# A change to a kernel

A Trainium2 kernel in Tile for eight cores. Each change is traced through the code before it is run; then its result is given, and at the end why.

## The inputs

From the reference program:

~~~python
D_MODEL = 2048
BATCH = 1
SEQ = 256
DEPTH = 1
MIX_W = D_MODEL
DN_HEADS = 8
DN_HEAD_DIM = MIX_W // (2 * DN_HEADS)
DN_W = DN_HEADS * DN_HEAD_DIM
SB_HEADS = 8
SB_HEAD_DIM = MIX_W // (2 * SB_HEADS)
SB_W = SB_HEADS * SB_HEAD_DIM
CONV_K = 4
DN_CHUNK = 64
SB_BLOCK = 128
D_FF = ((8 * D_MODEL // 3 + 255) // 256) * 256
PLE_DIM = 256
RMS_EPS = 1e-6
L2_EPS = 1e-6
IN_SIZES = (DN_W, DN_W, DN_W, DN_W, DN_HEADS, DN_HEADS, SB_W, SB_W, SB_W)
IN_COLS = sum(IN_SIZES)
IN_SPLITS = tuple(int(s) for s in np.cumsum(IN_SIZES)[:-1])
kernel_name = "hybrid_deltanet_stickbreaking_macaron_block"
_drawn_inputs = setup_float32
def setup_float32(seed: int = 0) -> dict:
    key = jax.random.key(0)
    ks = jax.random.split(key, 24)
    f32 = jnp.float32
    nrm = lambda k, shape, fan_in: jax.random.normal(k, shape, f32) * (fan_in ** -0.5)
    gain = lambda k, shape: 1.0 + 0.02 * jax.random.normal(k, shape, f32)
    dt = jnp.exp(jax.random.uniform(ks[20], (DEPTH, DN_HEADS), f32, np.log(1e-3), np.log(1e-1)))
    return {
        "x": jax.random.normal(ks[0], (BATCH, SEQ, D_MODEL), f32),
        "p": jax.random.normal(ks[1], (DEPTH, BATCH, SEQ, PLE_DIM), f32),
        "ffn1_norm": gain(ks[2], (DEPTH, D_MODEL)),
        "ffn1_w_gu": nrm(ks[3], (DEPTH, D_MODEL, 2 * D_FF), D_MODEL),
        "ffn1_w_down": nrm(ks[4], (DEPTH, D_FF, D_MODEL), D_FF),
        "mix_norm": gain(ks[5], (DEPTH, D_MODEL)),
        "w_in": nrm(ks[6], (DEPTH, D_MODEL, IN_COLS), D_MODEL),
        "dn_conv": nrm(ks[7], (DEPTH, CONV_K, 3 * DN_W), CONV_K),
        "dn_a_log": jnp.log(jax.random.uniform(ks[8], (DEPTH, DN_HEADS), f32, 1.0, 16.0)),
        "dn_dt_bias": dt + jnp.log(-jnp.expm1(-dt)),
        "dn_out_norm": gain(ks[9], (DEPTH, DN_HEAD_DIM)),
        "w_out": nrm(ks[10], (DEPTH, MIX_W, D_MODEL), MIX_W),
        "ffn2_norm": gain(ks[11], (DEPTH, D_MODEL)),
        "ffn2_w_gu": nrm(ks[12], (DEPTH, D_MODEL, 2 * D_FF), D_MODEL),
        "ffn2_w_down": nrm(ks[13], (DEPTH, D_FF, D_MODEL), D_FF),
        "ple_norm": gain(ks[14], (DEPTH, D_MODEL)),
        "ple_w_gate": nrm(ks[15], (DEPTH, D_MODEL, D_MODEL), D_MODEL),
        "ple_w_proj": nrm(ks[16], (DEPTH, PLE_DIM, D_MODEL), PLE_DIM),
        "final_norm": gain(ks[17], (D_MODEL,)),
    }
def setup_float32(seed=0):
    import zlib
    import numpy as np
    out = dict(_drawn_inputs(seed))
    spreads = {}
    factors = {'ffn1_norm': 6.215,
     'mix_norm': 3.966,
     'dn_out_norm': 22.244,
     'ffn2_norm': 22.129,
     'ple_norm': 200.0,
     'final_norm': 22.538,
     'ple_w_gate': 30.872,
     'p': 8.0,
     'ple_w_proj': 8.0}
    for name, (base, spread) in spreads.items():
        noise = np.random.default_rng([zlib.crc32(name.encode()), seed]).standard_normal(out[name].shape)
        drawn = base * np.exp(spread * noise) if base else spread * noise
        out[name] = __import__('jax').numpy.asarray(drawn.astype(out[name].dtype))
    for name, factor in factors.items():
        out[name] = (out[name] * factor).astype(out[name].dtype)
    return out
def setup_inputs():
    return {k: jnp.asarray(v).astype(jnp.bfloat16) for k, v in setup_float32(0).items()}
~~~

## The kernel

This version passes the check below.

~~~python
import contextlib
import ml_dtypes
import numpy as np
from concourse import bass, mybir
BF = mybir.dt.bfloat16
HF = mybir.dt.float16
F32 = mybir.dt.float32
OP = mybir.AluOpType
AF = mybir.ActivationFunctionType
ALL8 = ("core_a", "core_b", "hbm")
GROUPS = [list(range(8))]
D = 2048
FF = 704
UO = FF + 64
NEG = -1.0e30
PAY = 129
ASC = 2.0 ** -4
OSC = 2.0 ** -4
FSC = 2.0 ** -8
NSC = (2.0 ** -2, 2.0 ** -6, 2.0 ** -11)
B = {"T4": 4, "RX": 2, "F2": 3, "S1": 5, "SH": 10, "H2": 5, "HH": 26}
def input_shard_spec():
    return {
        "ffn1_w_down": (None, ALL8, None),
        "ffn2_w_down": (None, ALL8, None),
        "mix_norm": (None, ALL8),
        "ffn2_norm": (None, ALL8),
        "ple_norm": (None, ALL8),
        "w_out": (None, None, ALL8),
        "ple_w_gate": (None, None, ALL8),
        "ple_w_proj": (None, None, ALL8),
        "final_norm": (ALL8,),
    }
def _constants():
    i = np.arange(128)
    p, f = i[:, None], i[None, :]
    c = {}
    c["ident"] = (p == f)
    c["triu"] = (p <= f)
    c["ntril"] = -1.0 * (p >= f)
    c["nones"] = -np.ones((128, 128))
    c["negL"] = np.where(p > f, 0.0, NEG)
    c["negU"] = np.where(p < f, 0.0, NEG)
    c["negUi"] = np.where(p <= f, 0.0, NEG)
    c["mU"] = (p < f)
    prev = 1
    for b in (2, 8, 32, 128):
        c["m%d" % b] = -1.0 * (((p // b) == (f // b)) & ((p // prev) != (f // prev)))
        prev = b
    names = list(c)
    return names, np.concatenate([c[n].astype(np.float32) for n in names], axis=1)
class Ev:
    def __init__(self):
        self.t = None
class Order:
    SEM = 0.2
    def __init__(self):
        self.now = self.end = 0.0
        self.free = {}
        self.ready = {}
        self.ev = {}
        self.q = []
        self.hi = False
    def e(self, name):
        return self.ev.setdefault(name, Ev())
    def set(self, name, t=None):
        self.e(name).t = max(self.now, self.end) if t is None else t
    def span(self, eng, dur, at=None):
        t = max(self.now if at is None else at, self.free.get(eng, 0.0)) + dur
        self.free[eng] = t
        return t
    def op(self, eng, fn, args, kw):
        aps = [a for a in (*args, *kw.values()) if hasattr(a, "free_size")]
        if not aps:
            return
        o, reads = aps[0], aps[1:]
        n = 1
        for d in o.shape[1:]:
            n *= d
        if eng == "pe":
            dur = 0.07 * n / 128 * (4 if reads[0].dtype == F32 else 1)
            dur = max(dur, 0.03)
        elif eng == "act":
            dur = 0.1 + 0.00083 * n
        elif eng == "dve":
            slow = fn in ("tensor_tensor", "scalar_tensor_tensor") or any(".PSUM" in str(a.space) or "PS" in str(a.space) for a in reads)
            dur = 0.065 + (0.00105 if slow else 0.00053) * n
        else:
            dur = 0.5
        t0 = self.now
        for a in reads:
            w = self.ready.get(a.tensor.name)
            if w:
                t0 = max(t0, w[0] + (0.0 if w[1] == eng else self.SEM))
        t = self.span(eng, dur, t0)
        for a in [o] + [kw[k] for k in ("accum_out",) if kw.get(k) is not None]:
            self.ready[a.tensor.name] = (t, eng)
        self.end = max(self.end, t)
    def coll(self, rcv, late=0.5):
        go = max(self.now + 0.9, self.free.get("pool", 0.0) + 0.3)
        t = self.span("dma", 1.5, go) + late
        self.free["pool"] = go
        self.ready[rcv.tensor.name if hasattr(rcv, "tensor") else rcv[:].tensor.name] = (t, "pool")
        return t - self.now
    def add(self, gen, late=0.0):
        self.q.append([0.0, late, gen, None])
    def run(self):
        while self.q:
            best = None
            for it in self.q:
                if it[3] is not None:
                    if it[3].t is None:
                        continue
                    it[0] = max(it[0], it[3].t)
                    it[3] = None
                if best is None or it[0] + it[1] < best[0] + best[1]:
                    best = it
            assert best is not None, "stuck"
            self.now = best[0]
            self.end = 0.0
            try:
                y = next(best[2])
            except StopIteration:
                self.q.remove(best)
                continue
            best[0] = max(self.now, self.end)
            if isinstance(y, str):
                best[3] = self.e(y)
            elif y is not None:
                best[0] = max(best[0], self.now + y)
class Eng:
    def __init__(self, order, real, name):
        self._o, self._r, self._n = order, real, name
    def __getattr__(self, fn):
        real = getattr(self._r, fn)
        def call(*a, **k):
            r = real(*a, **k)
            self._o.op(self._n, fn, a, k)
            return r
        return call
def kernel(tc, ins, outs):
    with contextlib.ExitStack() as st:
        _body(tc, ins, outs[0], st)
def _body(tc, ins, out, st):
    nc = tc.nc
    O = Order()
    V, S, G, T = (Eng(O, e, n) for e, n in ((nc.vector, "dve"), (nc.scalar, "act"), (nc.gpsimd, "pool"), (nc.tensor, "pe")))
    names, cdata = _constants()
    cdram = nc.inline_tensor(cdata.astype(ml_dtypes.bfloat16), name="kconst")
    pid = nc.sync.partition_id()
    ppid = nc.gpsimd.partition_id()
    pool = st.enter_context(tc.sbuf_pool(name="sb", bufs=1))
    wk = st.enter_context(tc.sbuf_pool(name="wk", bufs=2))
    pp = st.enter_context(tc.psum_pool(name="ps", bufs=8))
    ET = mybir.EngineType
    st.enter_context(tc.manual_schedule(engines={ET.SP, ET.PE, ET.Activation, ET.DVE}))
    SYNC = mybir.DependencyInfo(mybir.DependencyClass.Sync, mybir.DependencyReason.DATA)
    def psum():
        return pp.tile([128, 512], F32, tag="ps", name="ps")
    def s1(n="s1"):
        return wk.tile([128, 256], F32, tag="S1", bufs=B["S1"], name=n)
    def sh(n="sh", dt=F32):
        return wk.tile([128, 128], dt, tag="SH", bufs=B["SH"], name=n)
    def h2(n="h2"):
        return wk.tile([128, 2, 128], HF, tag="H2", bufs=B["H2"], name=n)
    def hh(n="hh"):
        return wk.tile([128, 128], HF, tag="HH", bufs=B["HH"], name=n)
    def f2(n="f2"):
        return wk.tile([128, 512], F32, tag="F2", bufs=B["F2"], name=n)
    def col(n):
        return wk.tile([128, 1], F32, tag="c_" + n, name=n)
    def flat(ap):
        return ap.rearrange("p c f -> p (c f)")
    S.preload_act_table_set("natural_log_exp_and_others")
    ident_bf = pool.tile([128, 128], BF, name="ident_bf")
    cst = pool.tile([128, len(names) * 128], F32, name="cst")
    x_sb = pool.tile([128, 2, D], BF, tag="X8", name="x_sb")
    xTa = pool.tile([128, 2, 16, 128], HF, tag="XT", name="xTa")
    xs = pool.tile([128, 2, 256], BF, tag="xs", name="xs")
    wi = pool.tile([128, 16, 6, 128], BF, name="wi")
    wv = pool.tile([128, 16, 130], BF, name="wv")
    hT = [pool.tile([128, 2, 128], F32, name="hT%d" % h) for h in range(2)]
    eps6 = pool.tile([128, 1], F32, name="eps6")
    V.memset(eps6[:], 1e-6)
    ones_bf = pool.tile([128, 128], BF, name="ones_bf")
    V.memset(ones_bf[:], 1.0)
    mhalf = pool.tile([128, 1], F32, name="mhalf")
    V.memset(mhalf[:], -0.5)
    n1r = pool.tile([16, 128], BF, name="n1r")
    n1 = pool.tile([128, 16], F32, name="n1")
    rows = pool.tile([32, 128], BF, name="rows")
    V.memset(rows[:], 0.0)
    rowsT = pool.tile([128, 32], F32, name="rowsT")
    hp = pool.tile([128, 2], BF, name="hp")
    wpj = pool.tile([128, 2, 256], BF, name="wpj")
    fbc = pool.tile([128, 256], BF, name="fbc")
    pre = pool.tile([128, 3, 260], HF, name="pre")
    V.memset(pre[:, :, 0:3], 0.0)
    kT = pool.tile([128, 2, 128], HF, name="kT")
    qT = pool.tile([128, 2, 128], HF, name="qT")
    skT = pool.tile([128, 2, 128], HF, name="skT")
    sqT = pool.tile([128, 2, 128], HF, name="sqT")
    sv = pool.tile([128, 2, 128], HF, name="sv")
    state = pool.tile([128, 128], HF, name="state")
    diag = pool.tile([128, 3, 4, 128], BF, name="diag")
    ident_h = pool.tile([128, 128], HF, name="ident_h")
    ident_s = pool.tile([128, 128], HF, name="ident_s")
    nws = pool.tile([128, 3, 2], F32, name="nws")
    hpf = pool.tile([128, 2], F32, name="hpf")
    nA = pool.tile([128, 1], F32, name="nA")
    triuA = pool.tile([128, 128], F32, name="triuA")
    pph = pool.tile([128, 2, 256], F32, name="pph")
    W = {}
    def C(n):
        k = names.index(n)
        return cst[:, k * 128:(k + 1) * 128]
    epsn = {}
    for sc in NSC + (FSC, 1.0):
        t = pool.tile([128, 1], F32, name="epsn%d" % len(epsn))
        V.memset(t[:], 1e-6 * sc * sc)
        epsn[sc] = t
    def rstd_col(src, sc, nm):
        r = col(nm)
        S.activation(r[:], src, AF.Ln, scale=sc * sc / D, bias=epsn[sc][:])
        S.activation(r[:], r[:], AF.Exp, scale=-0.5)
        return r
    def bcast_col(c, nm):
        ps = psum()
        T.matmul(ps[:, 0:128], c.to_broadcast([128, 128]), C("ident"), start=True, stop=True)
        r = sh(nm)
        S.copy(r[:], ps[:, 0:128])
        return r
    hist = []
    def ld(o, i, us, lag=None, ev=None):
        d = nc.sync.dma_start(out=o, in_=i)
        if lag and len(hist) >= lag:
            tc.add_manual_dep(d.ins, hist[-lag][0].ins.name, SYNC, reason="bounded dma queue")
            O.now = max(O.now, hist[-lag][1])
        t = O.span("dma", us, O.now + 1.3) + 1.5
        if us >= 0.5:
            hist.append((d, t))
        if ev:
            O.set(ev, t)
        yield 0.4
    def ldp(o, i):
        nc.gpsimd.dma_start(out=o, in_=i)
        O.span("pool", 1.0)
    xr = ins["x"][0].rearrange("(t p) d -> p t d", p=128)
    win = ins["w_in"][0].rearrange("(a p) n -> p a n", p=128)
    def loads():
        yield from ld(ident_bf[:], cdram[:, 0:128], 0.1)
        yield from ld(x_sb[:, 0], xr[:, 0], 1.6)
        yield from ld(n1r[:], ins["ffn1_norm"][0].rearrange("(a p) -> a p", p=128), 0.1, ev="x0")
        for j, n in enumerate(("mix_norm", "ffn2_norm", "ple_norm")):
            ldp(rows[2 * j:2 * j + 2, :], ins[n][0].rearrange("(c p) -> c p", p=128))
        for c in range(3):
            ldp(rows[6 + 4 * c:10 + 4 * c, :], ins["dn_conv"][0][:, bass.ds(ppid * 128 + c * 1024, 128)])
        ldp(rows[18:19, :], ins["dn_out_norm"][0:1, :])
        ldp(hp[:, 0:1], ins["dn_a_log"][0:1, bass.ds(ppid, 1)].to_broadcast([128, 1]))
        ldp(hp[:, 1:2], ins["dn_dt_bias"][0:1, bass.ds(ppid, 1)].to_broadcast([128, 1]))
        W["gu1"] = []
        wg = ins["ffn1_w_gu"][0].rearrange("(a p) n -> p a n", p=128)
        for i in range(4):
            t = pool.tile([128, 4, UO + FF], BF, tag="w1_%d" % i, name="w1_1_%d" % i)
            W["gu1"].append(t)
            for o in range(2):
                yield from ld(t[:, :, o * UO:o * UO + FF], wg[:, 4 * i:4 * i + 4, bass.ds(pid * FF + o * 8 * FF, FF)], 2.185,
                              ev="gu1_%d" % i if o else None)
            if i == 0:
                yield from ld(x_sb[:, 1], xr[:, 1], 1.6, ev="x1")
        cb = W["cb"] = wk.tile([128, len(names) * 128], BF, tag="T4", bufs=B["T4"], name="cb")
        yield from ld(cb[:], cdram[:], 1.2, ev="cst")
        W["dn1"] = []
        wd = ins["ffn1_w_down"][0]
        for q in range(4):
            t = pool.tile([128, 6, 512], BF, tag="w2_%d" % q, name="w2_1_%d" % q)
            V.memset(t[64:128, 5], 0.0)
            W["dn1"].append(t)
            yield from ld(t[:, 0:5], wd[0:640, q * 512:(q + 1) * 512].rearrange("(a p) n -> p a n", p=128), 1.986)
            yield from ld(t[0:64, 5], wd[640:704, q * 512:(q + 1) * 512], 0.2, ev="dn1_%d" % q)
            if q == 0:
                yield from ld(xs[:], xr[:, :, bass.ds(pid * 256, 256)], 0.4, ev="small")
        offs = [0, 1024, 2048, 3072, 4112, 5136]
        def wib(c):
            for hh in range(4):
                yield from ld(wi[:, 4 * hh:4 * hh + 4, c], win[:, 4 * hh:4 * hh + 4, bass.ds(pid * 128 + offs[c], 128)], 0.728, lag=4,
                              ev="wi%d" % c if hh == 3 else None)
        with nc.allow_non_contiguous_dma(reason="two columns of w_in"):
            yield from ld(wv[:, :, 128:129], win[:, :, bass.ds(pid + 4096, 1)], 0.9, lag=4)
            yield from ld(wv[:, :, 129:130], win[:, :, bass.ds(pid + 4104, 1)], 0.9, lag=4)
        for hh in range(4):
            yield from ld(wv[:, 4 * hh:4 * hh + 4, 0:128], win[:, 4 * hh:4 * hh + 4, bass.ds(pid * 128 + 6160, 128)], 0.728, lag=4,
                          ev="wv" if hh == 3 else None)
        yield from wib(1)
        yield from wib(0)
        for c in (2, 3, 5, 4):
            yield from wib(c)
        yield "gu1done"
        wo = W["wo"] = pool.tile([128, 16, 256], BF, tag="XT", name="wo")
        for hh in range(4):
            yield from ld(wo[:, 4 * hh:4 * hh + 4], ins["w_out"][0].rearrange("(a p) n -> p a n", p=128)[:, 4 * hh:4 * hh + 4], 0.8, lag=4,
                          ev="wo" if hh == 3 else None)
        wg = ins["ffn2_w_gu"][0].rearrange("(a p) n -> p a n", p=128)
        W["gu2"] = []
        for i in range(4):
            t = pool.tile([128, 4, UO + FF], BF, tag="w1_%d" % i, name="w1_2_%d" % i)
            W["gu2"].append(t)
            for o in range(2):
                for hh in range(4):
                    yield from ld(t[:, hh, o * UO:o * UO + FF], wg[:, 4 * i + hh, bass.ds(pid * FF + o * 8 * FF, FF)], 0.55, lag=4,
                                  ev="gu2_%d" % i if o and hh == 3 else None)
        yield "res"
        p_sb = W["p_sb"] = pool.tile([128, 2, 256], BF, tag="xs", name="p_sb")
        yield from ld(p_sb[:], ins["p"][0, 0].rearrange("(t p) d -> p t d", p=128), 0.4)
        yield from ld(wpj[:], ins["ple_w_proj"][0].rearrange("(a p) n -> p a n", p=128), 0.4)
        yield from ld(fbc[:], ins["final_norm"][:].rearrange("(o n) -> o n", o=1).to_broadcast([128, 256]), 0.2, ev="wp")
        yield "dn1done"
        W["dn2"] = []
        wd = ins["ffn2_w_down"][0]
        for q in range(4):
            t = pool.tile([128, 6, 512], BF, tag="w2_%d" % q, name="w2_2_%d" % q)
            V.memset(t[64:128, 5], 0.0)
            W["dn2"].append(t)
            yield from ld(t[:, 0:2], wd[0:256, q * 512:(q + 1) * 512].rearrange("(a p) n -> p a n", p=128), 0.8, lag=4)
            yield from ld(t[:, 2:5], wd[256:640, q * 512:(q + 1) * 512].rearrange("(a p) n -> p a n", p=128), 1.2, lag=4)
            yield from ld(t[0:64, 5], wd[640:704, q * 512:(q + 1) * 512], 0.2, ev="dn2_%d" % q)
        wgt = W["wgt"] = pool.tile([128, 16, 256], BF, tag="X8", name="wgt")
        for hh in range(8):
            yield from ld(wgt[:, 2 * hh:2 * hh + 2], ins["ple_w_gate"][0].rearrange("(a p) n -> p a n", p=128)[:, 2 * hh:2 * hh + 2], 0.5,
                          lag=4, ev="wgt" if hh == 7 else None)
    def misc():
        yield "cst"
        V.tensor_copy(cst[:], W["cb"][:])
        V.tensor_copy(ident_h[:], ident_bf[:])
        V.tensor_scalar(ident_s[:], ident_bf[:], 1.0 / ASC, None, OP.mult)
        O.set("cst_ok")
        yield "small"
        ps = psum()
        pb = ps[:].bitcast(BF)
        T.transpose(pb[:, 0:32], rows[:], ident_bf[0:32, 0:32])
        for h in range(2):
            for c in range(2):
                T.transpose(pb[:, 128 + h * 256 + c * 128:256 + h * 256 + c * 128], xs[:, h, c * 128:(c + 1) * 128], ident_bf[:])
        V.tensor_copy(rowsT[:], pb[:, 0:32])
        for h in range(2):
            V.tensor_copy(flat(hT[h][:]), pb[:, 128 + h * 256:384 + h * 256])
        O.set("res")
        for j in range(3):
            V.tensor_scalar(nws[:, j], rowsT[:, 2 * j:2 * j + 2], NSC[j], None, OP.mult)
        for c in range(3):
            for k in range(4):
                V.tensor_scalar(diag[:, c, k], ident_bf[:], rowsT[:, 6 + 4 * c + k:7 + 4 * c + k], None, OP.mult)
        V.tensor_copy(hpf[:], hp[:])
        yield "lnexp"
        S.activation(nA[:], hpf[:, 0:1], AF.Exp)
        V.tensor_scalar(triuA[:], C("triu"), nA[:], -1.0, OP.mult, OP.mult)
        yield "gu2a"
        pT = wk.tile([128, 2, 256], BF, tag="S1", bufs=B["S1"], name="pT")
        ps = psum()
        pb = ps[:].bitcast(BF)
        for t in range(2):
            for a in range(2):
                T.transpose(pb[:, (a * 2 + t) * 128:(a * 2 + t + 1) * 128], W["p_sb"][:, t, a * 128:(a + 1) * 128], ident_bf[:])
        V.tensor_copy(flat(pT[:]), pb[:, 0:512])
        ps = psum()
        for t in range(2):
            for a in range(2):
                T.matmul(ps[:, t * 256:(t + 1) * 256], pT[:, a, t * 128:(t + 1) * 128], wpj[:, a], start=a == 0, stop=a == 1)
        V.tensor_scalar(flat(pph[:]), ps[:], 0.5, None, OP.mult)
    def ffn_banks():
        return [psum() for _ in range(3)]
    def ffn_k(banks, w, k, rhs):
        tg = lambda f: banks[0][:, f * 128:(f + 1) * 128] if f < 4 else banks[1][:, 0:128]
        tu = lambda f: banks[2][:, f * 128:(f + 1) * 128] if f < 4 else banks[1][:, 128:256]
        wt, kk = w[k // 4], k % 4
        a, z = k == 0, k == 15
        kw = dict(stop=z, skip_group_check=True)
        for f in range(5):
            if f == 3:
                yield
            T.matmul(tg(f), wt[:, kk, f * 128:(f + 1) * 128], rhs, start=a and f in (0, 4), **kw)
            T.matmul(tu(f), wt[:, kk, UO + f * 128:UO + (f + 1) * 128], rhs, start=a and f == 0, **kw)
        T.matmul(banks[1][:, 256:384], wt[:, kk, 640:768], rhs, start=False, **kw)
    def ffn_act(banks, rbc, silu):
        act = wk.tile([128, 6, 128], HF, tag="act", name="act")
        V.memset(act[64:128, 5], 0.0)
        pieces = [(banks[0][:, 0:512], banks[2][:, 0:512], 0, 128, 0, 4),
                  (banks[1][:, 0:128], banks[1][:, 128:256], 0, 128, 4, 5),
                  (banks[1][0:64, 256:384], banks[1][64:128, 256:384], 64, 64, 5, 6)]
        r3 = lambda ap: ap.rearrange("p (a f) -> p a f", f=128)
        hold = []
        for pg, pu, ub, n_, f0, f1 in pieces:
            n = (f1 - f0) * 128
            bc = lambda b0, n_=n_, m=f1 - f0: rbc[b0:b0 + n_, :].unsqueeze(1).to_broadcast([n_, m, 128])
            mk = f2 if n == 512 else sh
            g, u, s = [mk(x)[0:n_, 0:n] for x in ("fg", "fu", "fs")]
            V.tensor_tensor(r3(g), r3(pg), bc(0), OP.mult)
            if silu:
                S.activation(s, g, AF.Silu)
            else:
                V.tensor_scalar(g, g, -40.0, None, OP.max)
                S.activation(s, g, AF.Exp, scale=-1.0)
            hold.append((g, u, s, pu, bc(ub), n_, f0, f1))
        yield
        for g, u, s, pu, b_, n_, f0, f1 in hold:
            V.scalar_tensor_tensor(r3(u), r3(pu), 0.5 * ASC, b_, OP.mult, OP.mult)
            if not silu:
                V.tensor_tensor(u, u, g, OP.mult)
                S.activation(s, s, AF.Ln, bias=1.0)
                S.activation(s, s, AF.Exp, scale=-1.0)
        yield
        for g, u, s, pu, b_, n_, f0, f1 in hold:
            V.tensor_tensor(flat(act[0:n_, f0:f1]), u, s, OP.mult)
        yield
        return act
    def ffn_down(which, act, h):
        snd = wk.tile([128, 16, 128], HF, tag="T4", bufs=B["T4"], name="snd")
        for q in range(4):
            yield "dn%d_%d" % (which, q)
            ps = psum()
            wt = W["dn%d" % which][q]
            for m in range(4):
                for f in range(6):
                    T.matmul(ps[:, m * 128:(m + 1) * 128], wt[:, f, m * 128:(m + 1) * 128], act[:, f, :], start=f == 0, stop=f == 5)
                yield
            dst = flat(snd[:, q * 4:(q + 1) * 4])
            (V.tensor_copy if q % 2 == 0 else S.copy)(dst, ps[:])
        return snd
    def exch_rs(snd, h, nm):
        rcv = wk.tile([128, 8, 2, 128], HF, tag="RX", bufs=B["RX"], name="rsr" + nm)
        with tc.collective(replica_groups=GROUPS, shared_outs=[rcv[:]], sems=1, stream="r%d" % h) as cc:
            cc.remote_dma_broadcast_einops(rcv[:], snd[:].rearrange("p (s c) f -> p s c f", c=2), remote_sem=cc.sems[0],
                                           rearrange="R p S c f -> S p R c f")
            cc.wait_inc(cc.sems[0], 16, acquire=[rcv[:]])
        yield O.coll(rcv, 0.5 + h)
        ps = psum()
        for r in range(8):
            T.matmul(ps[:, 0:256], ident_s[:], flat(rcv[:, r]), start=r == 0, stop=r == 7)
        yield
        V.tensor_tensor(flat(hT[h][:]), ps[:, 0:256], flat(hT[h][:]), OP.add)
    def exch_ag(h, j, nm):
        pay = wk.tile([128, PAY], F32, tag="pay", name="pay" + nm)
        sq = wk.tile([128, 256], BF, tag="H2", bufs=B["H2"], name="hsq")
        S.activation(sq[:], flat(hT[h][:]), AF.Square)
        V.tensor_tensor(pay[:, 0:128].bitcast(HF).rearrange("p (c f) -> p c f", c=2), hT[h][:],
                        nws[:, j].unsqueeze(2).to_broadcast([128, 2, 128]), OP.mult)
        yield
        ps = psum()
        for c in range(2):
            T.matmul(ps[:, 0:1], sq[:, c * 128:(c + 1) * 128], ones_bf[:, 0:1], start=c == 0, stop=c == 1)
        yield
        V.tensor_copy(pay[:, 128:129], ps[:, 0:1])
        rcv = wk.tile([128, 8, PAY], F32, tag="agr", name="agr" + nm)
        with tc.collective(replica_groups=GROUPS, shared_outs=[rcv[:]], sems=1, stream="g%d" % h) as cc:
            cc.remote_dma_broadcast_einops(rcv[:], pay[:], remote_sem=cc.sems[0], repeat="R p f -> S p R f")
            cc.wait_inc(cc.sems[0], 16, acquire=[rcv[:]])
        O.set("ag_" + nm, O.now)
        yield O.coll(rcv, 0.5 + h)
        return rcv
    def rstd_of(rcv, sc, pw=False):
        ss = col("nss")
        V.reduce_sum(ss[:], rcv[:, :, 128:129], axis=mybir.AxisListType.XY)
        if pw:
            r = col("nr")
            V.tensor_scalar(ss[:], ss[:], sc * sc / D, 1e-6 * sc * sc, OP.mult, OP.add)
            G.tensor_tensor(r[:], ss[:], mhalf[:], OP.pow)
            return r
        return rstd_col(ss[:], sc, "nr")
    def rhs_ag(rcv):
        return lambda k: rcv[:, k // 2, (k % 2) * 64:(k % 2) * 64 + 64].bitcast(HF)
    R = {}
    def ffn1(h):
        yield "x%d" % h
        if h == 0:
            ps = psum()
            pb = ps[:].bitcast(BF)
            T.transpose(pb[:, 0:16], n1r[:], ident_bf[0:16, 0:16])
            V.tensor_copy(n1[:], pb[:, 0:16])
        for b in range(2):
            ps = psum()
            pb = ps[:].bitcast(BF)
            for a in range(8):
                k = b * 8 + a
                T.transpose(pb[:, a * 128:(a + 1) * 128], x_sb[:, h, k * 128:(k + 1) * 128], ident_bf[:])
            yield
            V.tensor_tensor(xTa[:, h, b * 8:(b + 1) * 8], pb.rearrange("p (a f) -> p a f", f=128),
                            n1[:, b * 8:(b + 1) * 8].unsqueeze(2).to_broadcast([128, 8, 128]), OP.mult)
        sq = wk.tile([128, D], BF, tag="T4", bufs=B["T4"], name="xsq")
        ss = col("xss")
        S.activation(sq[:], x_sb[:, h], AF.Square, accum_out=ss[:])
        r = rstd_col(ss[:], 1.0, "xr")
        banks = ffn_banks()
        for i in range(4):
            yield "gu1_%d" % i
            if h == 0:
                V.tensor_copy(W["gu1"][i][:, :, FF:UO], W["gu1"][i][:, :, UO + 640:UO + 704])
            if h == 1:
                yield "g1a_%d" % i
            for k in range(4 * i, 4 * i + 4):
                while h == 1 and O.hi:
                    yield 0.3
                O.hi = h == 0
                yield from ffn_k(banks, W["gu1"], k, xTa[:, h, k])
                yield
            O.hi = False
            if h == 0:
                O.set("g1a_%d" % i)
        if h == 1:
            O.set("gu1done")
        yield "cst_ok"
        rbc = bcast_col(r[:], "rbc1")
        if h == 0:
            S.preload_act_table_set("silu_and_others")
        act = yield from ffn_act(banks, rbc, True)
        if h == 1:
            S.preload_act_table_set("natural_log_exp_and_others")
            O.set("lnexp")
        yield "gu1done" if h == 0 else "down0"
        snd = yield from ffn_down(1, act, h)
        O.set("down%d" % h)
        if h == 1:
            O.set("dn1done")
        yield "res" if h == 0 else "ag_a0"
        yield from exch_rs(snd, h, "a%d" % h)
        R["m", h] = yield from exch_ag(h, 0, "a%d" % h)
        O.set("m%d" % h)
    M = {}
    def blk(rhs, ps, off, c):
        for k in range(16):
            T.matmul(ps[:, off:off + 128], wi[:, k, c], rhs(k), start=k == 0, stop=k == 15)
            if k % 4 == 3:
                yield
    def inproj(h):
        yield "m%d" % h
        if h == 1:
            yield "ip0"
        rcv = R["m", h]
        rhs = rhs_ag(rcv)
        rc = rstd_of(rcv, NSC[0])
        nrc = M["nrc", h] = col("nrc")
        V.tensor_scalar(nrc[:], rc[:], -1.0, None, OP.mult)
        M["rc", h] = rc
        yield "wv"
        psV = M["psV", h] = psum()
        for k in range(16):
            T.matmul(psV[:, 0:130], rhs(k), wv[:, k], start=k == 0, stop=k == 15)
            if k % 4 == 3:
                yield
        M["rbc", h] = bcast_col(rc[:], "rbcm")
        O.set("ab%d" % h)
        yield "wi1"
        psA = M["psA", h] = psum()
        yield from blk(rhs, psA, 0, 1)
        O.set("k%d" % h)
    def inproj2(h):
        yield "k%d" % h
        rhs = rhs_ag(R["m", h])
        psB = M["psB", h] = psum()
        for c, off in ((0, 0), (2, 128), (3, 256)):
            yield "wi%d" % c
            yield from blk(rhs, psB, off, c)
        O.set("qvz%d" % h)
        pss = M["pss", h] = psum()
        for c, off in ((5, 128), (4, 0)):
            yield "wi%d" % c
            yield from blk(rhs, pss, off, c)
        O.set("sb%d" % h)
        O.set("ip%d" % h)
    def sigmoid(y, x):
        S.activation(y, x, AF.Exp, scale=-1.0)
        S.activation(y, y, AF.Ln, bias=1.0)
        S.activation(y, y, AF.Exp, scale=-1.0)
    def gates(h):
        yield "ab%d" % h
        psV, rc, nrc = M["psV", h], M["rc", h], M["nrc", h]
        ea = wk.tile([128, 2], F32, tag="ea", name="ea")
        x1 = col("x1")
        V.scalar_tensor_tensor(x1[:], psV[:, 128:129], rc[:], hpf[:, 1:2], OP.mult, OP.add)
        V.scalar_tensor_tensor(ea[:, 0:1], x1[:], -1.0, x1[:], OP.mult, OP.min)
        V.tensor_scalar(ea[:, 1:2], psV[:, 129:130], nrc[:], 40.0, OP.mult, OP.min)
        yield
        S.activation(ea[:], ea[:], AF.Exp)
        S.activation(ea[:], ea[:], AF.Ln, bias=1.0)
        yield
        gl = col("gl")
        V.scalar_tensor_tensor(gl[:], x1[:], 0.0, ea[:, 0:1], OP.max, OP.add)
        nlb = col("nlb")
        V.tensor_scalar(nlb[:], ea[:, 1:2], -1.0, None, OP.mult)
        beta = M["beta", h] = col("beta")
        S.activation(beta[:], ea[:, 1:2], AF.Exp, scale=-1.0)
        S.activation(sv[:, h], psV[:, 0:128], AF.Copy, scale=rc[:])
        yield
        psg = M["psg", h] = psum()
        T.matmul(psg[:, 256:257], triuA[:], gl[:], start=True, stop=True)
        T.matmul(psg[:, 0:128], gl[:].to_broadcast([128, 128]), triuA[:], start=True, stop=False)
        T.matmul(psg[:, 0:128], nlb[:].to_broadcast([128, 128]), C("ident"), start=False, stop=True)
        T.matmul(psg[:, 128:256], gl[:].to_broadcast([128, 128]), triuA[:], start=True, stop=True)
        yield
        gneg = col("gneg")
        V.tensor_scalar(gneg[:], psg[:, 256:257], -1.0, None, OP.mult)
        dd = M["dd", h] = wk.tile([128, 3, 128], F32, tag="dd", name="dd")
        kn = names.index("negU")
        V.tensor_tensor(flat(dd[:, 1:3]), psg[:, 0:256], cst[:, kn * 128:(kn + 2) * 128], OP.add)
        gbc = col("gbc")
        V.tensor_tensor(gbc[:], psg[:, 256:257], nlb[:], OP.add)
        V.scalar_tensor_tensor(dd[:, 0], psg[:, 128:256], -1.0, C("negL"), OP.mult, OP.add)
        if h == 0:
            gl_ = col("glast")
            V.tensor_copy(gl_[:], psg[:, 255:256])
        else:
            nb = M["nb"] = col("nb")
            V.tensor_scalar(nb[:], beta[:], -1.0, None, OP.mult)
        yield
        S.activation(dd[:, 1:3], dd[:, 1:3], AF.Exp, bias=gneg[:])
        S.activation(dd[:, 0], dd[:, 0], AF.Exp, bias=gbc[:])
        if h == 0:
            el = M["el"] = col("el")
            S.activation(el[:], gneg[:], AF.Exp, bias=gl_[:])
        else:
            eg = M["eg"] = col("eg")
            S.activation(eg[:], psg[:, 256:257], AF.Exp)
            qe = M["qe"] = sh("qe")
            S.activation(qe[:], psg[:, 128:256], AF.Exp)
        yield
        dmU = M["dmU", h] = wk.tile([128, 4, 128], HF, tag="dmU", name="dmU")
        km = names.index("m2")
        for a in (0, 2):
            V.tensor_tensor(dmU[:, a:a + 2], dd[:, 1].unsqueeze(1).to_broadcast([128, 2, 128]),
                            cst[:, (km + a) * 128:(km + a + 2) * 128].rearrange("p (a f) -> p a f", a=2), OP.mult)
            if a == 0:
                dmL = M["dmL", h] = sh("dmL")
                V.tensor_tensor(dmL[:], dd[:, 0], C("m2"), OP.mult)
        O.set("gates%d" % h)
    def vz(h):
        yield "qvz%d" % h
        psB, rbc = M["psB", h], M["rbc", h]
        for c, o in ((0, 0), (2, 128)):
            V.tensor_tensor(pre[:, c, 3 + h * 128:131 + h * 128], psB[:, o:o + 128], rbc[:], OP.mult)
        zz = sh("zz")
        V.tensor_tensor(zz[:], psB[:, 256:384], rbc[:], OP.mult)
        yield
        psc = psum()
        for c, o in ((0, 0), (2, 128)):
            for k in range(4):
                T.matmul(psc[:, o:o + 128], diag[:, c, k], pre[:, c, h * 128 + k:h * 128 + k + 128], start=k == 0, stop=k == 3)
        yield
        xc = f2("xcv")
        V.tensor_scalar(xc[:, 0:256], psc[:, 0:256], -40.0, None, OP.max)
        V.tensor_scalar(xc[:, 256:384], zz[:], -40.0, None, OP.max)
        yield
        y = f2("yv")
        sigmoid(y[:, 0:384], xc[:, 0:384])
        yield
        yq = sh("yq")
        yv = hh("yvs")
        V.tensor_tensor(yv[:], y[:, 128:256], xc[:, 128:256], OP.mult)
        V.tensor_tensor(yq[:], y[:, 0:128], xc[:, 0:128], OP.mult)
        sq2 = wk.tile([128, 128], BF, tag="HH", bufs=B["HH"], name="sqq")
        V.tensor_tensor(sq2[:], yq[:], yq[:], OP.mult)
        yield
        pst = psum()
        ptb = pst[:].bitcast(HF)
        T.transpose(ptb[:, 0:128], yv[:], ident_h[:])
        psn = psum()
        T.matmul(psn[:, 0:128], ones_bf[:], sq2[:], start=True, stop=True)
        yield
        rn = sh("rnq")
        S.activation(rn[:], psn[:, 0:128], AF.Ln, bias=eps6[:])
        S.activation(rn[:], rn[:], AF.Exp, scale=-0.5)
        yield
        V.scalar_tensor_tensor(qT[:, h], yq[:], 128.0 ** -0.5, rn[:], OP.mult, OP.mult)
        psQ = psum()
        T.matmul(psQ[:, 0:128], kT[:, h], qT[:, h], start=True, stop=True)
        zs = M["zs", h] = sh("zs")
        V.scalar_tensor_tensor(zs[:], xc[:, 256:384], rowsT[:, 18:19], y[:, 256:384], OP.mult, OP.mult)
        yield "gates%d" % h
        vt = M["vt", h] = hh("vt") if h == 0 else sh("vt")
        if h == 0:
            S.activation(vt[:], ptb[:, 0:128], AF.Copy, scale=M["beta", h][:])
        else:
            S.copy(vt[:], ptb[:, 0:128])
        at = M["at", h] = hh("at")
        V.tensor_tensor(at[:], psQ[:, 0:128], M["dd", h][:, 2], OP.mult)
        if h == 1:
            qeb = M["qeb"] = hh("qeb")
            V.tensor_tensor(qeb[:], M["qe"][:], qT[:, 1], OP.mult)
        O.set("vt%d" % h)
    def dn(h):
        yield "k%d" % h
        psA, rbc = M["psA", h], M["rbc", h]
        V.tensor_tensor(pre[:, 1, 3 + h * 128:131 + h * 128], psA[:, 0:128], rbc[:], OP.mult)
        yield
        psc = psum()
        for k in range(4):
            T.matmul(psc[:, 0:128], diag[:, 1, k], pre[:, 1, h * 128 + k:h * 128 + k + 128], start=k == 0, stop=k == 3)
        yield
        xc = sh("xc")
        V.tensor_scalar(xc[:], psc[:, 0:128], -40.0, None, OP.max)
        yield
        y = sh("y")
        sigmoid(y[:], xc[:])
        yield
        ys = hh("ys")
        V.tensor_tensor(ys[:], y[:], xc[:], OP.mult)
        sq2 = wk.tile([128, 128], BF, tag="HH", bufs=B["HH"], name="sqk")
        V.tensor_tensor(sq2[:], ys[:], ys[:], OP.mult)
        yield
        psn = psum()
        T.matmul(psn[:, 0:128], ones_bf[:], sq2[:], start=True, stop=True)
        yield
        rn = sh("rn")
        S.activation(rn[:], psn[:, 0:128], AF.Ln, bias=eps6[:])
        S.activation(rn[:], rn[:], AF.Exp, scale=-0.5)
        yield
        V.tensor_tensor(kT[:, h], ys[:], rn[:], OP.mult)
        yield
        psG = psum()
        T.matmul(psG[:, 0:128], kT[:, h], kT[:, h], start=True, stop=True)
        O.set("kT%d" % h)
        yield "gates%d" % h
        dmU = M["dmU", h]
        LU = wk.tile([128, 4, 128], HF, tag="LU", name="LU")
        P0 = hh("P0")
        V.tensor_tensor(P0[:], psG[:, 0:128], M["dmL", h][:], OP.mult)
        V.tensor_tensor(LU[:, 0:2], psG[:, 0:128].unsqueeze(1).to_broadcast([128, 2, 128]), dmU[:, 0:2], OP.mult)
        Tm = hh("T")
        V.tensor_tensor(Tm[:], P0[:], ident_h[:], OP.add)
        Sm = hh("S")
        V.tensor_tensor(Sm[:], LU[:, 0], ident_h[:], OP.add)
        yield
        for l in range(1, 4):
            last = l == 3
            Lt = LU[:, l]
            pe_, pet = psum(), psum()
            T.matmul(pet[:, 0:128], Tm[:], Lt, start=True, stop=True)
            T.matmul(pe_[:, 0:128], Lt, Tm[:], start=True, stop=True)
            yield
            E, ET_ = hh("E"), hh("ET")
            S.copy(ET_[:], pet[:, 0:128])
            V.tensor_copy(E[:], pe_[:, 0:128])
            if l == 1:
                V.tensor_tensor(LU[:, 2:4], psG[:, 0:128].unsqueeze(1).to_broadcast([128, 2, 128]), dmU[:, 2:4], OP.mult)
            yield
            pxt, pf = psum(), psum()
            T.matmul(pxt[:, 0:128], E[:], Sm[:], start=True, stop=True)
            T.matmul(pf[:, 0:128], ET_[:], E[:], start=True, stop=True)
            if not last:
                px = psum()
                T.matmul(px[:, 0:128], Sm[:], E[:], start=True, stop=True)
            yield
            F, XT, X = hh("F"), hh("XT"), hh("X")
            S.copy(F[:], pf[:, 0:128])
            V.tensor_tensor(XT[:], pxt[:, 0:128], Sm[:], OP.add)
            if not last:
                V.tensor_tensor(X[:], px[:, 0:128], Tm[:], OP.add)
            yield
            if not last:
                p3 = psum()
                T.matmul(p3[:, 0:128], XT[:], F[:], start=True, stop=True)
            p4 = psum()
            T.matmul(p4[:, 0:128], F[:], XT[:], start=True, stop=True)
            yield
            if not last:
                Tm = hh("T")
                V.tensor_tensor(Tm[:], p3[:, 0:128], X[:], OP.add)
            Sm = hh("S")
            V.tensor_tensor(Sm[:], p4[:, 0:128], XT[:], OP.add)
            yield
        yield "vt%d" % h
        vt = M["vt", h]
        if h == 0:
            Rr = vt
            pk = psum()
            pkb = pk[:].bitcast(HF)
            T.transpose(pkb[:, 0:128], kT[:, 0], ident_h[:])
            ktm = hh("ktm")
            S.copy(ktm[:], pkb[:, 0:128])
        else:
            yield "state"
            psk = psum()
            T.matmul(psk[:, 0:128], kT[:, 1], state[:], start=True, stop=True)
            qeb = M["qeb"]
            r0 = sh("r0")
            V.scalar_tensor_tensor(r0[:], psk[:, 0:128], M["eg"][:], vt[:], OP.mult, OP.subtract)
            Rr = hh("R")
            V.tensor_scalar(Rr[:], r0[:], M["nb"][:], None, OP.mult)
            yield
        psv2 = psum()
        T.matmul(psv2[:, 0:128], Sm[:], Rr[:], start=True, stop=True)
        pso = psum()
        if h == 1:
            T.matmul(pso[:, 0:128], state[:], qeb[:], start=True, stop=False)
        yield
        vn = hh("vn")
        V.tensor_copy(vn[:], psv2[:, 0:128])
        yield
        T.matmul(pso[:, 0:128], vn[:], M["at", h][:], start=h == 0, stop=True)
        if h == 0:
            vs = hh("vs")
            S.activation(vs[:], psv2[:, 0:128], AF.Copy, scale=M["el"][:])
        yield
        osq = wk.tile([128, 128], BF, tag="HH", bufs=B["HH"], name="osq")
        S.activation(osq[:], pso[:, 0:128], AF.Square)
        if h == 0:
            psS = psum()
            T.matmul(psS[:, 0:128], ktm[:], vs[:], start=True, stop=True)
            S.copy(state[:], psS[:, 0:128])
            O.set("state")
        yield
        psr = psum()
        T.matmul(psr[:, 0:128], ones_bf[:], osq[:], start=True, stop=True)
        yield
        ro = sh("ro")
        S.activation(ro[:], psr[:, 0:128], AF.Ln, scale=1.0 / 128, bias=eps6[:])
        S.activation(ro[:], ro[:], AF.Exp, scale=-0.5)
        yield
        yield "sbdone%d" % h
        V.scalar_tensor_tensor(ro[:], ro[:], OSC, M["zs", h][:], OP.mult, OP.mult)
        V.tensor_tensor(M["opay", h][:, 0], pso[:, 0:128], ro[:], OP.mult)
        yield
        orc = wk.tile([128, 8, 2, 128], HF, tag="RX", bufs=B["RX"], name="orc%d" % h)
        with tc.collective(replica_groups=GROUPS, shared_outs=[orc[:]], sems=1, stream="r%d" % h) as cc:
            cc.remote_dma_broadcast_einops(orc[:], M["opay", h][:], remote_sem=cc.sems[0], repeat="R p c f -> S p R c f")
            cc.wait_inc(cc.sems[0], 16, acquire=[orc[:]])
        yield O.coll(orc, 0.5 + h)
        yield "wo"
        psw = psum()
        wo = W["wo"]
        for m in range(2):
            yield
            for k in range(16):
                T.matmul(psw[:, m * 128:(m + 1) * 128], wo[:, k, m * 128:(m + 1) * 128], orc[:, k % 8, k // 8], start=k == 0, stop=k == 15)
        yield
        V.scalar_tensor_tensor(flat(hT[h][:]), psw[:, 0:256], 1.0 / OSC, flat(hT[h][:]), OP.mult, OP.add)
        R["f", h] = yield from exch_ag(h, 1, "b%d" % h)
        O.set("f%d" % h)
    def sb(h):
        yield "sb%d" % h
        pss, rbc = M["pss", h], M["rbc", h]
        V.tensor_tensor(skT[:, h], pss[:, 128:256], rbc[:], OP.mult)
        V.scalar_tensor_tensor(sqT[:, h], pss[:, 0:128], 128.0 ** -0.5, rbc[:], OP.mult, OP.mult)
        opay = M["opay", h] = wk.tile([128, 2, 128], HF, tag="opay", name="opay")
        yield
        nb_ = h + 1
        n = nb_ * 128
        psz = psum()
        for b in range(nb_):
            T.matmul(psz[:, b * 128:(b + 1) * 128], skT[:, b], sqT[:, h], start=b == 0, stop=False, skip_group_check=True)
        yield
        az = s1("az")
        S.activation(az[:, 0:n], psz[:, 0:n], AF.Abs)
        S.activation(az[:, 0:n], az[:, 0:n], AF.Exp, scale=-1.0)
        yield
        S.activation(az[:, 0:n], az[:, 0:n], AF.Ln, bias=1.0)
        yield
        sp = s1("sp")
        V.scalar_tensor_tensor(sp[:, 0:n], psz[:, 0:n], 0.0, az[:, 0:n], OP.max, OP.add)
        V.tensor_tensor(sp[:, n - 128:n], sp[:, n - 128:n], C("mU"), OP.mult)
        yield
        for b in range(nb_):
            T.matmul(psz[:, b * 128:(b + 1) * 128], C("ntril"), sp[:, b * 128:(b + 1) * 128], start=False, stop=True, skip_group_check=True)
            if b < nb_ - 1:
                T.matmul(psz[:, b * 128:(b + 1) * 128], C("nones"), sp[:, n - 128:n], start=False, stop=True, skip_group_check=True)
        yield
        la = s1("la")
        V.scalar_tensor_tensor(la[:, n - 128:n], psz[:, n - 128:n], 0.0, C("negU"), OP.min, OP.add)
        if nb_ == 2:
            V.tensor_scalar(la[:, 0:128], psz[:, 0:128], 0.0, None, OP.min)
        yield
        aT = wk.tile([128, 256], HF, tag="H2", bufs=B["H2"], name="aT")
        S.activation(aT[:, 0:n], la[:, 0:n], AF.Exp)
        yield
        psa = psum()
        for b in range(nb_):
            T.matmul(psa[:, 0:128], sv[:, b], aT[:, b * 128:(b + 1) * 128], start=b == 0, stop=b == nb_ - 1)
        yield
        S.activation(opay[:, 1], psa[:, 0:128], AF.Copy, scale=OSC)
        O.set("sbdone%d" % h)
    def ffn2(h):
        yield "f%d" % h
        if h == 1:
            yield "gu2a"
        rcv = R["f", h]
        rc = rstd_of(rcv, NSC[1])
        rhs = rhs_ag(rcv)
        banks = ffn_banks()
        for k in range(16):
            if k % 4 == 0:
                yield "gu2_%d" % (k // 4)
                if h == 0:
                    wt = W["gu2"][k // 4]
                    V.tensor_copy(wt[:, :, FF:UO], wt[:, :, UO + 640:UO + 704])
            yield from ffn_k(banks, W["gu2"], k, rhs(k))
            yield
            if k == 3:
                rbc = bcast_col(rc[:], "rbc2")
        O.set("gu2a" if h == 0 else "gu2b")
        act = yield from ffn_act(banks, rbc, False)
        if h == 1:
            S.preload_act_table_set("silu_and_others")
        yield "gu2b" if h == 0 else "down2_0"
        snd = yield from ffn_down(2, act, h)
        O.set("down2_%d" % h)
        yield from exch_rs(snd, h, "c%d" % h)
        R["p", h] = yield from exch_ag(h, 2, "c%d" % h)
        pst = psum()
        for c in range(2):
            T.transpose(pst[:, c * 128:(c + 1) * 128], hT[h][:, c], C("ident"))
        htm = s1("htm")
        V.tensor_copy(htm[:], pst[:, 0:256])
        rcv = R["p", h]
        rc = rstd_of(rcv, NSC[2], True)
        V.tensor_scalar(rc[:], rc[:], 0.5, None, OP.mult)
        rhs = rhs_ag(rcv)
        yield "wgt"
        psz = psum()
        for k in range(16):
            T.matmul(psz[:, 0:256], rhs(k), W["wgt"][:, k], start=k == 0, stop=k == 15)
        yield
        th = s1("th")
        S.activation(th[:], psz[:, 0:256], AF.Tanh, scale=rc[:])
        yield
        V.scalar_tensor_tensor(th[:], th[:], 1.0, pph[:, h], OP.add, OP.mult)
        V.tensor_tensor(htm[:], htm[:], th[:], OP.add)
        yield
        pay = wk.tile([128, PAY], F32, tag="pay", name="payf%d" % h)
        sq = s1("hsqf")
        ssf = col("ssf")
        S.activation(sq[:], htm[:], AF.Square, accum_out=ssf[:])
        V.scalar_tensor_tensor(pay[:, 0:128].bitcast(HF), htm[:], FSC, fbc[:], OP.mult, OP.mult)
        V.tensor_copy(pay[:, 128:129], ssf[:])
        yield
        rcv = wk.tile([128, 8, PAY], F32, tag="agr", name="agrf%d" % h)
        with tc.collective(replica_groups=GROUPS, shared_outs=[rcv[:]], sems=1, stream="g%d" % h) as cc:
            cc.remote_dma_broadcast_einops(rcv[:], pay[:], remote_sem=cc.sems[0], repeat="R p f -> S p R f")
            cc.wait_inc(cc.sems[0], 16, acquire=[rcv[:]])
        yield O.coll(rcv, 0.5 + h)
        rf = rstd_of(rcv, FSC, True)
        ob = wk.tile([128, 8, 256], BF, tag="T4", bufs=B["T4"], name="ob")
        V.tensor_scalar(ob[:], rcv[:, :, 0:128].bitcast(HF), rf[:], None, OP.mult)
        nc.sync.dma_start(out=out[0, h * 128:(h + 1) * 128, :], in_=ob[:].rearrange("p r f -> p (r f)"))
    O.add(loads())
    for g, late in ((ffn1, 0.0), (gates, 0.0), (inproj, 0.0), (dn, 0.0), (inproj2, 0.25), (vz, 0.15), (sb, 0.2), (ffn2, 0.5)):
        O.add(g(0), late)
    for g, late in ((ffn1, 0.0), (gates, 0.3), (inproj, 0.35), (dn, 0.3), (inproj2, 0.5), (vz, 0.4), (sb, 0.4), (ffn2, 0.5)):
        O.add(g(1), late)
    O.add(misc(), 0.6)
    O.run()
~~~

## The check

Each version is built for the chip and then run in the instruction-level simulator with its race detector on. The run must end, and the outputs must be finite and agree with the reference within bounds. A version can fail by a data race, a semaphore race, a deadlock, NaN or inf, wrong values, a read of memory that it has not written, or a refusal by the build. The simulator fills memory that was never written with NaN and refuses most reads of bytes that still belong to an earlier tile. Tile gives a tile its slot at its first write; tiles of one tag take their slots in the order in which the code first writes them, while other ready work may be reordered; a deadlock over slots is found when the kernel is built.

## Change 1, to the kernel above

~~~diff
--- before.py
+++ after.py
@@ -231,13 +231,13 @@
         S.copy(r[:], ps[:, 0:128])
         return r
     hist = []
-    def ld(o, i, us, lag=None, ev=None):
+    def ld(o, i, us, lag=None, ev=None, bound=False):
         d = nc.sync.dma_start(out=o, in_=i)
         if lag and len(hist) >= lag:
             tc.add_manual_dep(d.ins, hist[-lag][0].ins.name, SYNC, reason="bounded dma queue")
             O.now = max(O.now, hist[-lag][1])
         t = O.span("dma", us, O.now + 1.3) + 1.5
-        if us >= 0.5:
+        if us >= 0.5 or bound:
             hist.append((d, t))
         if ev:
             O.set(ev, t)
@@ -263,11 +263,15 @@
         for i in range(4):
             t = pool.tile([128, 4, UO + FF], BF, tag="w1_%d" % i, name="w1_1_%d" % i)
             W["gu1"].append(t)
-            for o in range(2):
-                yield from ld(t[:, :, o * UO:o * UO + FF], wg[:, 4 * i:4 * i + 4, bass.ds(pid * FF + o * 8 * FF, FF)], 2.185,
-                              ev="gu1_%d" % i if o else None)
-            if i == 0:
-                yield from ld(x_sb[:, 1], xr[:, 1], 1.6, ev="x1")
+            for a in ((0, 1, 4) if i == 0 else (0, 2, 4) if i == 1 else (0, 4),):
+                for lo, hi in zip(a, a[1:]):
+                    for o in range(2):
+                        yield from ld(t[:, lo:hi, o * UO:o * UO + FF], wg[:, 4 * i + lo:4 * i + hi, bass.ds(pid * FF + o * 8 * FF, FF)],
+                                      0.546 * (hi - lo), ev="gu1_%d" % (4 * i + lo) if o else None)
+                    if i == 0 and lo == 0:
+                        yield from ld(x_sb[:, 1], xr[:, 1], 1.6, ev="x1")
+                    for k in range(4 * i + lo + 1, 4 * i + hi):
+                        O.set("gu1_%d" % k, O.e("gu1_%d" % (4 * i + lo)).t)
         cb = W["cb"] = wk.tile([128, len(names) * 128], BF, tag="T4", bufs=B["T4"], name="cb")
         yield from ld(cb[:], cdram[:], 1.2, ev="cst")
         W["dn1"] = []
@@ -307,7 +311,7 @@
             W["gu2"].append(t)
             for o in range(2):
                 for hh in range(4):
-                    yield from ld(t[:, hh, o * UO:o * UO + FF], wg[:, 4 * i + hh, bass.ds(pid * FF + o * 8 * FF, FF)], 0.55, lag=4,
+                    yield from ld(t[:, hh, o * UO:o * UO + FF], wg[:, 4 * i + hh, bass.ds(pid * FF + o * 8 * FF, FF)], 0.55, lag=3,
                                   ev="gu2_%d" % i if o and hh == 3 else None)
         yield "res"
         p_sb = W["p_sb"] = pool.tile([128, 2, 256], BF, tag="xs", name="p_sb")
@@ -321,8 +325,8 @@
             t = pool.tile([128, 6, 512], BF, tag="w2_%d" % q, name="w2_2_%d" % q)
             V.memset(t[64:128, 5], 0.0)
             W["dn2"].append(t)
-            yield from ld(t[:, 0:2], wd[0:256, q * 512:(q + 1) * 512].rearrange("(a p) n -> p a n", p=128), 0.8, lag=4)
-            yield from ld(t[:, 2:5], wd[256:640, q * 512:(q + 1) * 512].rearrange("(a p) n -> p a n", p=128), 1.2, lag=4)
+            for a in range(5):
+                yield from ld(t[:, a], wd[a * 128:(a + 1) * 128, q * 512:(q + 1) * 512], 0.4, lag=4, bound=True)
             yield from ld(t[0:64, 5], wd[640:704, q * 512:(q + 1) * 512], 0.2, ev="dn2_%d" % q)
         wgt = W["wgt"] = pool.tile([128, 16, 256], BF, tag="X8", name="wgt")
         for hh in range(8):
@@ -455,7 +459,7 @@
             cc.remote_dma_broadcast_einops(rcv[:], pay[:], remote_sem=cc.sems[0], repeat="R p f -> S p R f")
             cc.wait_inc(cc.sems[0], 16, acquire=[rcv[:]])
         O.set("ag_" + nm, O.now)
-        yield O.coll(rcv, 0.5 + h)
+        yield O.coll(rcv, 0.5 + h if j != 1 else 1.3)
         return rcv
     def rstd_of(rcv, sc, pw=False):
         ss = col("nss")
@@ -490,21 +494,20 @@
         S.activation(sq[:], x_sb[:, h], AF.Square, accum_out=ss[:])
         r = rstd_col(ss[:], 1.0, "xr")
         banks = ffn_banks()
-        for i in range(4):
-            yield "gu1_%d" % i
+        for k in range(16):
             if h == 0:
-                V.tensor_copy(W["gu1"][i][:, :, FF:UO], W["gu1"][i][:, :, UO + 640:UO + 704])
-            if h == 1:
-                yield "g1a_%d" % i
-            for k in range(4 * i, 4 * i + 4):
-                while h == 1 and O.hi:
+                yield "gu1_%d" % k
+                wt = W["gu1"][k // 4]
+                V.tensor_copy(wt[:, k % 4, FF:UO], wt[:, k % 4, UO + 640:UO + 704])
+            else:
+                yield "g1a_%d" % k
+                while O.hi:
                     yield 0.3
-                O.hi = h == 0
-                yield from ffn_k(banks, W["gu1"], k, xTa[:, h, k])
-                yield
+            O.hi = h == 0
+            yield from ffn_k(banks, W["gu1"], k, xTa[:, h, k])
             O.hi = False
             if h == 0:
-                O.set("g1a_%d" % i)
+                O.set("g1a_%d" % k)
         if h == 1:
             O.set("gu1done")
         yield "cst_ok"
@@ -942,7 +945,7 @@
     O.add(loads())
     for g, late in ((ffn1, 0.0), (gates, 0.0), (inproj, 0.0), (dn, 0.0), (inproj2, 0.25), (vz, 0.15), (sb, 0.2), (ffn2, 0.5)):
         O.add(g(0), late)
-    for g, late in ((ffn1, 0.0), (gates, 0.3), (inproj, 0.35), (dn, 0.3), (inproj2, 0.5), (vz, 0.4), (sb, 0.4), (ffn2, 0.5)):
+    for g, late in ((ffn1, 0.0), (gates, 0.3), (inproj, 0.35), (dn, 0.3), (inproj2, 2.0), (vz, 0.8), (sb, 0.8), (ffn2, 0.5)):
         O.add(g(1), late)
     O.add(misc(), 0.6)
     O.run()
~~~

### Trace

**Step 1. The hunks.**
- `ld` gains `bound`, which only decides entry into `hist`.
- gu1 loads: tiles `w1_0` and `w1_1` are split along dim 1. Events become `gu1_0` to `gu1_15`.
- gu2 loads: lag 4 becomes 3.
- dn2 loads: five single-row-block DMAs per quarter (tags `w2_q`) with `bound=True`.
- `exch_ag`: the modelled delay for j=1 becomes 1.3.
- `ffn1`: events `gu1_k`/`g1a_k` per k, the pad copy per k, and `O.hi` released after every k. A `yield` goes.
- `inproj2(1)`, `vz(1)` and `sb(1)` get larger `late` values.

**Step 2. Does the gu1 split cover all rows and events?**
The trailing comma in `(0, 4),)` makes a one-element tuple, so `a` is one of the three tuples.
- i=0: (0,1) sets event 0, and (1,4) sets 1 and then 2, 3.
- i=1: (0,2) sets 4, 5, and (2,4) sets 6, 7.
- i=2 sets 8 to 11, and i=3 sets 12 to 15.

All 16 events and all four row blocks per tile are present. `x1` is still set, after (0,1).

**Step 3. Is the pad written before it is read?**
`wt[:, k % 4, FF:UO]` is columns 704:768, copied from 1408:1472, the last 64 loaded up-columns (768+704=1472). The copy is 64 wide on both sides, BF to BF in SBUF. `ffn_k` reads `wt[:, kk, 640:768]` after it in h=0; h=1 emits only after `g1a_k`. Closed by `yield "gu1_%d" % k` standing before the copy.

**Step 4. dn2, gu2 and hist.**
Row blocks a=0..4 cover rows 0 to 639, and the 64-row tail is unchanged. Each manual dependency points at an older DMA in `hist`, so a lag of 3 or the 0.4 entries only lengthen waits on earlier work. No cycle comes from there.

**Step 5. PSUM flags under finer interleaving.**
h=0 and h=1 use separate bank triples. In each, `start` fires at k=0 on `tg(0)`, `tg(4)` and `tu(0)`, one per bank; later groups of that bank find cleared bits and overwrite, the rule the Trainium skill states on its PSUM page. Interleaving two triples does not touch this.

**Step 6. The agr tag with the new delay.**
Two slots. The allocation of f0 follows `inproj2(0)` through `sbdone0`; f1 follows `inproj2(1)`; p0 waits for `gu2b`, so f1 has been read. No slot is asked for ahead of its release.

**Step 7. Does ffn_act of h=0 now overlap that of h=1?**
F2 has three slots, and one `ffn_act` takes `fg`, `fs`, `fu` at 512 columns. DVE and Activation are manually scheduled, so emission order from `Order` is queue order. Formerly h=1 waited for `g1a_3`, set after h=0's k=15, and then had k=12..15 left: 4 × 11 × 0.07 = 3.1 modelled µs. Now only k=15 need follow h=0.

Lag estimate: with chunk 0 at time 0, the DMA chunks end near 4.9, 7.1, 9.3, 13.6 and 18.0. PE work is 32 × 0.77 = 24.6, so PE is the limit and h=0 stops stalling on loads. `O.hi` drops after each second half, so h=1 alternates with h=0 half by half. h=1 starts its k=0 near h=0's k=1 or 2 and so ends two or three k behind at most.

**Step 8. Emission times after t15, the end of h=0's k=15.**
`cst_ok` is set long before (about 20 against t15 about 27).

h=0, stage 1, is emitted at t15:
- The broadcast matmul ends about 0.7, behind one queued h=1 half; the copy ends about 1.1.
- DVE `g` pieces end at 1.9, 2.1 and 2.3.
- Silu pieces end at 2.63, 2.83 and 3.04. Stage 2 is therefore due at 3.04.

h=1 with two k left finishes near 1.8, or near 2.6 with three. Either is before 3.04, so its stage 1 is emitted before h=0's stage 2:
- ACT is booked to 3.04, so its copy ends at 3.25.
- `g` pieces end at 4.05, 4.25 and 4.45; Silu ends at 4.78, 4.98 and 5.19. Its stage 2 is due at 5.19.

h=0's stage 2, emitted at 3.04, finds DVE booked to 4.45: `u` ends at 5.05, 5.25 and 5.46. Its stage 3 is due at 5.46, after h=1's stage 2 at 5.19.

**Step 9. F2 slots in that order.**
1. h0 `fg` takes slot 1.
2. h0 `fs` takes slot 2.
3. h1 `fg` takes slot 3.
4. h1 `fs` takes slot 1, since h0 `fg` has its last read in Silu.
5. h0 `fu` takes slot 3 after h1's Silu.
6. h1 `fu`, written by `V.scalar_tensor_tensor(r3(u), ...)`, needs a slot. Slot 2 holds h0 `fs`, slot 1 h1 `fs`, slot 3 h0 `fu`.

Slots 2 and 3 are freed only by h0's `V.tensor_tensor(flat(act[0:n_, f0:f1]), u, s, OP.mult)`, which stands later on the same DVE queue. Slot 1 needs h1's own product, later still. That is a cycle.

**Step 10. How firm is the order?**
Whenever h=1's stage 1 precedes h=0's stage 2, h=1 is due at its first `g` plus about 1.13, and h=0 at the same point plus about 1.4. The relation does not depend on the exact lag, but the margin is only 0.27. A lag of four k would restore the old safe order, as in the passing code, where h=1 arrives near 3.4, after stage 2.

**Step 11. The later `late` values.**
They hold `rbcm` of h=1 and its psum tiles a little longer. `dn(1)` waits on `vt1` and `sbdone1`; a full count of SH and ps under the new order cannot be formed by hand.

**Step 12. Weighing.**
Loads, pad bytes and PSUM flags close. The forecast is a slot cycle on F2 between the two `ffn_act` calls of `ffn1`, found at the build. The doubt lies in the hand-computed modelled times.

Verdict before the run: it deadlocks (chance of passing: 36 in 100).

### Result

The version deadlocked.

~~~text
concourse.bass_interp.DeadlockException: Deadlock detected!
Tile fu_703 (needed by I-724, InstTensorScalarPtr from kernel.py::137) is waiting for a slot of tag 'F2' of pool 'wk' (bufs=3); all of that tag's slots are held by fs_665, fs_704, fu_664.
Tile w2_2_0_1673 (needed by I-1675, InstDMACopy from kernel.py::235) is waiting for a slot of tag 'w2_0' of pool 'sb' (bufs=1); all of that tag's slots are held by w2_1_0_212.
If the tiles on a line above must be live at the same time, raise bufs= for their tag or give some of them another tag.
Core 0, ins I-725, InstTensorScalarPtr from kernel.py::137 deadlocked waiting for instruction I-724, InstTensorScalarPtr from kernel.py::137 to start in instruction I-725
Core 0, ins I-726, InstTensorScalarPtr from kernel.py::137 deadlocked waiting for instruction I-725, InstTensorScalarPtr from kernel.py::137 to start in instruction I-726
Core 0, ins I-734, InstTensorTensor from kernels/tile_own_80a
~~~

## Trying a fix

Step 9 found it: `fu_703` is h=1's `fu`, `fs_704` its `fs`, `fu_664` and `fs_665` h=0's; I-724 to I-726 are h=1's stage 2. `w2_2_0_1673` only waits behind the stalled `down` matmuls. h=1's stage 1 must follow h=0's products.

~~~diff
--- before.py
+++ after.py
@@ -512,8 +512,11 @@
             O.set("gu1done")
         yield "cst_ok"
+        if h == 1:
+            yield "act1_0"
         rbc = bcast_col(r[:], "rbc1")
         if h == 0:
             S.preload_act_table_set("silu_and_others")
         act = yield from ffn_act(banks, rbc, True)
+        O.set("act1_%d" % h)
         if h == 1:
             S.preload_act_table_set("natural_log_exp_and_others")
~~~

h=1 now emits its broadcast and `g` pieces only after h=0's three products, so every F2 and SH slot of h=0 has its last use earlier in the queues. `gu1done` is set before the new wait, so the emission order has no circle. No space is added. The doubt is a second slot cycle on SH, HH or PSUM under the larger `late` values of `inproj2(1)`, `vz(1)` and `sb(1)`, uncounted in step 11. Chance of passing: 77 in 100.

The patched version passed the check.

The pass confirms that ordering the two `ffn_act` calls removes the slot cycle, and that no second fault stopped this version (it was not run on a chip). The cause's "must follow" is too strong: in the order of step 9, only h=1's 512-column `fu` write has to follow h=0's 512-column product, since the smaller pieces use SH and not F2. The patch gives up the overlap of the calls and keeps every hunk of the change. A wait before h=1's stage 2 alone was not tried.

## Why change 1 failed

The deciding rule comes from the check: a tile gets its slot at its first write. On a manually scheduled queue a first write that waits for a slot holds back everything emitted behind it, the releasing product included.

The passing kernel has the same `ffn_act` lines and three F2 slots. There `g1a_3`, set after h=0's k=15, left h=1 four k's of work. By step 10's estimate this put h=1's stage 1 behind h=0's stage 2, through modelled time alone. `act1_0` states a stricter order as an event: h=1's stage 1 comes after h=0's products.

On a chip. The build stops while the instructions are being ordered, so no program exists and nothing reaches a chip.

On a chip. The build stops while the instructions are being ordered, so no program exists and nothing reaches a chip.

The trace in hindsight. Step 9 decided it. Steps 7 and 8 recount: 44 matmuls at 0.07 make 3.08, and h=1's second stage at 5.19 and h=0's third at about 5.46 follow from the duration formulas. The lag of "two or three k" in step 7 was an estimate; the message confirms the order, not the lag. Step 11's doubt over the later `late` values, SH and psum is settled for the patched version only, which keeps those values and the SH count of 10, and whose `ffn_act` calls in `ffn1` no longer overlap.

To carry over. When a change brings two generator-ordered calls closer together on a manually scheduled queue, list the emitted order of their writes and releasing reads, and count the tiles of each shared tag live at every write against its bufs.
